# A change to a kernel

A Trainium2 kernel in Tile. Each change is traced through the code before it is run; then its result is given, and at the end why.

## The inputs

From the reference program:

~~~python
D_MODEL = 1024
BATCH = 1
SEQ = 256
DEPTH = 1
HEAD_DIM = 64
MOBA_HEADS = 8
MOBA_BLOCK = 256
MOBA_TOPK = 3
MOBA_Q_CHUNK = 8
DSA_HEADS = 8
DSA_TOPK = 256
DSA_Q_CHUNK = 16
IDX_HEADS = 8
IDX_DIM = 64
MEM_LEN = 256
X_HEADS = 4
X_HEAD_DIM = 128
ROPE_THETA = 10000.0
RMS_EPS = 1e-6
N_BRANCH = 3
MOBA_W = MOBA_HEADS * HEAD_DIM
DSA_W = DSA_HEADS * HEAD_DIM
X_W = X_HEADS * X_HEAD_DIM
IN_SIZES = (MOBA_W, MOBA_W, MOBA_W, MOBA_W, DSA_W, DSA_W, DSA_W, DSA_W,
            IDX_HEADS * IDX_DIM, IDX_DIM, IDX_HEADS, X_W, X_W, N_BRANCH * D_MODEL)
IN_WIDTH = 4 * MOBA_W + 4 * DSA_W + IDX_HEADS * IDX_DIM + IDX_DIM + IDX_HEADS + 2 * X_W + N_BRANCH * D_MODEL
kernel_name = 'hybrid_moba_dsa_xattn_gated_block'
NEG_INF = -jnp.inf
_drawn_inputs = setup_inputs
def setup_inputs(seed: int = 0) -> dict:
    key = jax.random.key(seed)
    ks = jax.random.split(key, 12)
    f32 = jnp.float32
    nrm = lambda k, shape, s: jax.random.normal(k, shape, f32) * s
    return {
        'x': nrm(ks[0], (BATCH, SEQ, D_MODEL), 1.0),
        'mem': nrm(ks[1], (BATCH, MEM_LEN, D_MODEL), 1.0),
        'g_in': 1.0 + nrm(ks[2], (DEPTH, D_MODEL), 0.02),
        'w_in': nrm(ks[3], (DEPTH, D_MODEL, IN_WIDTH), D_MODEL ** -0.5),
        'b_merge': nrm(ks[4], (DEPTH, N_BRANCH * D_MODEL), 0.1),
        'g_mem': 1.0 + nrm(ks[5], (DEPTH, D_MODEL), 0.02),
        'w_mem_kv': nrm(ks[6], (DEPTH, D_MODEL, 2 * X_W), D_MODEL ** -0.5),
        'w_up_moba': nrm(ks[7], (DEPTH, MOBA_W, D_MODEL), MOBA_W ** -0.5),
        'w_up_dsa': nrm(ks[8], (DEPTH, DSA_W, D_MODEL), DSA_W ** -0.5),
        'w_up_cross': nrm(ks[9], (DEPTH, X_W, D_MODEL), X_W ** -0.5),
        'w_out': nrm(ks[10], (DEPTH, D_MODEL, D_MODEL), D_MODEL ** -0.5),
        'g_final': 1.0 + nrm(ks[11], (D_MODEL,), 0.02),
    }
def setup_inputs(seed=0):
    import zlib
    import numpy as np
    out = dict(_drawn_inputs(seed))
    spreads = {}
    factors = {'g_in': 5.924, 'b_merge': 8.0, 'g_mem': 8.0, 'g_final': 2.828}
    for name, (base, spread) in spreads.items():
        noise = np.random.default_rng([zlib.crc32(name.encode()), seed]).standard_normal(out[name].shape)
        drawn = base * np.exp(spread * noise) if base else spread * noise
        out[name] = __import__('jax').numpy.asarray(drawn.astype(out[name].dtype))
    for name, factor in factors.items():
        out[name] = (out[name] * factor).astype(out[name].dtype)
    return out
~~~

## The kernel

This version passes the check below.

~~~python
from collections import defaultdict
from contextlib import ExitStack
import concourse.bass as bass
import concourse.tile as tile
from concourse import mybir
from concourse._compat import with_exitstack
F32 = mybir.dt.float32
F32R = mybir.dt.float32r
AF = mybir.ActivationFunctionType
OP = mybir.AluOpType
AX = mybir.AxisListType
P = 128
S = 256
D = 1024
NK = D // P
NH = 8
HD = 64
XH = 4
TOPK = 64
EPS = 1e-6
NEG = -1e30
TAKEN = -3e38
IN_BLOCKS = [
    ("i0", [(4096, 256), (4672, 8)]),
    ("i1", [(4352, 256), (4608, 64)]),
    ("mq", [(0, 512)]),
    ("mk0", [(512, 256)]),
    ("mk1", [(768, 256)]),
    ("mv", [(1024, 512)]),
    ("dq0", [(2048, 256)]),
    ("dq1", [(2304, 256)]),
    ("dk0", [(2560, 256)]),
    ("dk1", [(2816, 256)]),
    ("dv", [(3072, 512)]),
    ("xq0", [(4680, 256)]),
    ("xq1", [(4936, 256)]),
    ("mg0", [(1536, 256)]),
    ("mg1", [(1792, 256)]),
    ("dg0", [(3584, 256)]),
    ("dg1", [(3840, 256)]),
    ("xg0", [(5192, 256)]),
    ("xg1", [(5448, 256)]),
] + [(f"l{b}{c}", [(5704 + 1024 * b + 256 * c, 256)]) for b in range(3) for c in range(4)]
IN_BLOCKS = [
    (name + suffix, part)
    for name, parts in IN_BLOCKS
    for suffix, part in (
        (("", [(parts[0][0], P)]), ("+", [(parts[0][0] + P, P)]))
        if sum(c for _, c in parts) == 2 * P else (("", parts),)
    )
]
SPLIT_AHEAD = 3
LOAD_AHEAD = 6
WRAW = 4
WARM = 9
HALVED = 2
ORDER = (
    "mk0", "mk1", "dv", "i0", "i1", "xq0", "xq1", "dq0", "dq1", "dk0", "dk1", "xk0", "xk1",
    "xv", "dg0", "mg0", "mg1", "dg1", "xg0", "xg1", "l00", "l10", "u00", "l20", "u10", "u20",
    "l01", "u01", "l21", "l11", "u11", "u21", "l02", "u02", "l03", "l12", "l22", "l23", "u03",
    "u12", "l13", "u13", "u22", "u23",
)
LOAD_ROWS = 2.5
X_STATS = 7
IDX = (27, 28.5, 37)
TURNS = (('mq', 8.5, 14), ('mk', 13, 17), ('dq', 32.5, 35.5), ('dk', 38.5, 41.5))
M_PAIRS = ((20, 23.5), (23, 26), (25.5, 27.5), (27.5, 29.5))
D_PAIRS = ((45.5, 47.5), (47.5, 49), (49.5, 51.5), (53.5, 56))
X_HEADS = (43.5, 46, 48.5, 51)
GATES = 58
MEM = (7, 10.5, 13, 15.5, 23)
def block_places(blocks, nk):
    places, at = {}, 0
    for name, parts in blocks:
        n = sum(c for _, c in parts)
        places[name] = (at, n)
        at += P * nk * n
    return places
class Steps:
    def __init__(self):
        self.steps = []
        self.side = defaultdict(list)
        self.first = {}
        self.end = {}
    def add(self, load, mm):
        self.steps.append((load, mm))
    def at(self, step, fn, *args):
        self.side[step].append((fn, args))
@with_exitstack
def hybrid_layer_kernel(
    ctx: ExitStack,
    tc: tile.TileContext,
    x: bass.AP,
    xT: bass.AP,
    memT: bass.AP,
    x0g: bass.AP,
    w_in: bass.AP,
    w_kv: bass.AP,
    w_up: bass.AP,
    w_out: bass.AP,
    g_final: bass.AP,
    consts: bass.AP,
    out: bass.AP,
):
    nc = tc.nc
    const = ctx.enter_context(tc.tile_pool(name="const", bufs=1))
    raws = ctx.enter_context(tc.tile_pool(name="raws", bufs=4))
    ws = ctx.enter_context(tc.tile_pool(name="ws", bufs=SPLIT_AHEAD + 2))
    work = ctx.enter_context(tc.tile_pool(name="work", bufs=2))
    keep = ctx.enter_context(tc.tile_pool(name="keep", bufs=1))
    psum = ctx.enter_context(tc.tile_pool(name="psum", bufs=1, space=bass.MemoryType.PSUM))
    ctx.enter_context(tc.manual_schedule(engines={mybir.EngineType.PE, mybir.EngineType.Pool}))
    in_places = block_places(IN_BLOCKS, NK)
    plan = Steps()
    at = plan.at
    def k4(nm, dt=F32):
        return keep.tile([P, 4, S], dt, name=nm, tag="t4", bufs=6)
    def v4(nm):
        return keep.tile([P, 4, S], F32, name=nm, tag="v4", bufs=2)
    cst = const.tile([P, 512], F32, name="cst")
    x_first = const.tile([P, S + 2 * NK + 24], F32, name="x_first")
    ones = const.tile([P, P], F32, name="ones")
    eps_t = const.tile([P, 1], F32, name="eps_t")
    tab = const.tile([P, 2, P], F32, name="tab")
    tabT = const.tile([P, 2, S], F32, name="tabT")
    bias_c = const.tile([P, 3 * P], F32, name="bias_c")
    iw = const.tile([P, 2, NH], F32, name="iw")
    rB = const.tile([P, S], F32, name="rB")
    mB = const.tile([P, S], F32, name="mB")
    xs_rstd = const.tile([P, 2], F32, name="xs_rstd")
    ident_r = const.tile([P, P], F32R, name="ident_r")
    x_rstd = const.tile([P, 2], F32, name="x_rstd")
    m_rstd = const.tile([P, 2], F32, name="m_rstd")
    tab0 = cst[:, 0:256].rearrange("p (t c) -> p t c", t=2)
    ident = cst[:, 256:384]
    causal = cst[:, 384:512]
    acts = {}
    def load_act(src_t, gcol, nm, pair):
        if pair == 0:
            acts[nm, "raw"] = raws.tile([P, NK, S], F32, name=f"{nm}T", tag="xr", bufs=1)
            acts[nm] = [
                keep.tile([P, NK, S], F32R, name=f"{nm}{p}", tag=f"{nm}{p}") for p in ("hi", "lo")
            ]
        hi, lo = acts[nm]
        raw = acts[nm, "raw"][:, 2 * pair : 2 * pair + 2, :]
        if nm == "x" and pair == 0:
            nc.sync.dma_start(x_first, x0g)
            load_weights(0, 0)
            nc.sync.dma_start(raw[:, 1, :], src_t[:, 1, :])
            load_weights(0, 1)
        else:
            nc.sync.dma_start(raw, src_t[:, 2 * pair : 2 * pair + 2, :])
        return lambda: split_act(raw, hi, lo, gcol, pair, nm)
    def split_act(raw, hi, lo, gcol, pair, nm):
        for j in range(2):
            k = 2 * pair + j
            g = x_first[:, S + gcol + k : S + gcol + k + 1]
            src = x_first[:, 0:S] if nm == "x" and k == 0 else raw[:, j, :]
            nc.scalar.activation(hi[:, k, :], src, AF.Copy, scale=g)
            nc.vector.scalar_tensor_tensor(
                lo[:, k, :], src, g, hi[:, k, :].bitcast(F32),
                op0=OP.mult, op1=OP.subtract,
            )
        if nm == "e":
            square_sum(raw, nm, pair)
    def square_sum(raw, nm, pair):
        sq = work.tile([P, 2, S], F32, name=f"{nm}sq{pair}", tag=("esq" if pair == 0 else "gate"),
                       bufs=(1 if pair == 0 else 3))
        nc.scalar.activation(sq, raw, AF.Square)
        if pair == 0:
            acts[nm, "sq"] = sq
        else:
            nc.vector.tensor_tensor(acts[nm, "sq"], acts[nm, "sq"], sq, op=OP.add)
    def row_sums(nm):
        ps = psum.tile([P, 512], F32, name=f"{nm}ss", tag="tp", bufs=1)
        for t in range(2):
            for j in range(2):
                nc.tensor.matmul(
                    ps[:, t : t + 1], acts[nm, "sq"][:, j, t * P : (t + 1) * P], ones[:, 0:1],
                    start=j == 0, stop=j == 1,
                )
        return ps[:, 0:2]
    def rsqrt(r, ss, nm):
        v, sd, e = (work.tile([P, 2], F32, name=f"{nm}n{i}", tag=f"n{i}") for i in range(3))
        nc.vector.tensor_scalar(v, ss, 1.0 / D, EPS, op0=OP.mult, op1=OP.add)
        nc.scalar.activation(sd, v, AF.Sqrt)
        nc.vector.reciprocal(r, sd)
        nc.vector.tensor_tensor(e, r, r, op=OP.mult)
        nc.vector.tensor_tensor(e, e, v, op=OP.mult)
        nc.vector.tensor_scalar(e, e, -0.5, 1.5, op0=OP.mult, op1=OP.add)
        nc.vector.tensor_tensor(r, r, e, op=OP.mult)
    loaded, halves = {}, {}
    def load_weights(s, j=None):
        src, off, nk_all, n, k0, nk = plan.steps[s][0]
        if not j:
            loaded[s] = raws.tile([P, nk, n], F32, name=f"w{s}r", tag="wraw", bufs=WRAW)
        a, b = (0, nk) if j is None else (j, j + 1)
        v = bass.AP(
            tensor=src.tensor, offset=src.offset + off + (k0 + a) * n,
            ap=[[nk_all * n, P], [1, (b - a) * n]],
        )
        nc.sync.dma_start(loaded[s][:, a:b, :].rearrange("p k n -> p (k n)"), v)
    def split_weights(s):
        raw = loaded.pop(s)
        shape = list(raw.shape)
        hi = ws.tile(shape, F32R, name=f"w{s}h", tag="whi")
        lo = ws.tile(shape, F32R, name=f"w{s}l", tag="wlo")
        part = 1 if s < HALVED else shape[1]
        for j in range(0, shape[1], part):
            ks = slice(j, j + part)
            nc.scalar.copy(hi[:, ks, :], raw[:, ks, :])
            nc.vector.tensor_sub(lo[:, ks, :], raw[:, ks, :], hi[:, ks, :].bitcast(F32))
        halves[s] = (hi, lo)
    def product(ps, a, b, first, last):
        (ah, al), (bh, bl) = a, b
        nc.tensor.matmul(ps, ah, bh, start=first, stop=False)
        nc.tensor.matmul(ps, ah, bl, start=False, stop=False)
        nc.tensor.matmul(ps, al, bh, start=False, stop=last)
    accs = {}
    def acc_bank(nm):
        tag, bufs = {"mq1": ("sc", 2), "mk0": ("y", 1)}.get(nm[0:3], ("mm", 4))
        return psum.tile([P, 512], F32, name=f"{nm}ps", tag=tag, bufs=bufs)
    def acc_tiles(nm):
        accs[nm] = [acc_bank(f"{nm}_{t}") for t in range(2)]
    def gemm(nm, act, src, place, nk=NK):
        off, n = place
        plan.first[nm] = len(plan.steps)
        for k0 in range(0, nk, 2):
            def mm(w, half, k0=k0):
                if k0 + half == 0:
                    acc_tiles(nm)
                a = act()
                for kk in (half,):
                    k = k0 + kk
                    for t in range(2):
                        tok = slice(t * P, (t + 1) * P)
                        product(
                            accs[nm][t][:, :n], (a[0](k, tok), a[1](k, tok)),
                            (w[0][:, kk, :], w[1][:, kk, :]), k == 0, k == nk - 1,
                        )
            plan.add((src, off, nk, n, k0, 2), mm)
        plan.end[nm] = len(plan.steps)
    def products_t(ps, w, act, ks, nk, cols):
        a = act()
        for kk, k in enumerate(ks):
            product(
                ps, (w[0][:, kk, cols], w[1][:, kk, cols]),
                (a[0](k, slice(0, S)), a[1](k, slice(0, S))), k == 0, k == nk - 1,
            )
    def gemm_t(nm, act, src, off):
        plan.first[nm] = len(plan.steps)
        for f in range(2):
            def mm(w, half, f=f):
                if f + half == 0:
                    accs[nm] = acc_bank(nm).rearrange("p (f s) -> p f s", f=2)
                products_t(
                    accs[nm][:, f, :], [p[:, 4 * half : 4 * half + 4, :] for p in w],
                    act, range(4 * half, 4 * half + 4), NK, slice(0, P),
                )
            plan.add((src, off + f * P * NK * P, NK, P, 0, NK), mm)
        plan.end[nm] = len(plan.steps)
    def gemm_u(nm, act, src, off):
        plan.first[nm] = len(plan.steps)
        def mm(w, half):
            if half == 0:
                accs[nm] = acc_bank(nm).rearrange("p (f s) -> p f s", f=2)
            products_t(accs[nm][:, half, :], w, act, range(4), 4, slice(half * P, half * P + P))
        plan.add((src, off, 4, 2 * P, 0, 4), mm)
        plan.end[nm] = len(plan.steps)
    def gemm_kv(nm, off):
        for k0 in range(0, NK, 4):
            def mm(w, half, k0=k0):
                if k0 + half == 0:
                    accs[nm] = [acc_bank(f"{nm}_{f}")[:, 0:S] for f in range(2)]
                for f in range(2):
                    products_t(
                        accs[nm][f], [p[:, 2 * half : 2 * half + 2, :] for p in w], act_m,
                        range(k0 + 2 * half, k0 + 2 * half + 2), NK, slice(f * P, f * P + P),
                    )
            plan.add((w_kv, off, NK, 2 * P, k0, 4), mm)
        plan.end[nm] = len(plan.steps)
    def gemm_k(nm, act, src, place):
        off, n = place
        for k0 in range(0, NK, 2):
            def mm(w, half, k0=k0):
                if k0 + half == 0:
                    for hf in range(2):
                        accs[f"{nm}{hf}"] = [acc_bank(f"{nm}{hf}_{f}")[:, 0:S] for f in range(2)]
                for f in range(4):
                    products_t(
                        accs[f"{nm}{f // 2}"][f % 2], [p[:, half : half + 1, :] for p in w],
                        act, (k0 + half,), NK, slice(f * P, f * P + P),
                    )
            plan.add((src, off, NK, n, k0, 2), mm)
    def blocks_of(pair):
        return [lambda k, c, p=p: p[:, k, c] for p in pair]
    def act_x():
        return blocks_of(acts["x"])
    def act_m():
        return blocks_of(acts["e"])
    gated_y, u_split = {}, {}
    gemm("mv", act_x, w_in, in_places["mv"])
    gemm_k("mq", act_x, w_in, in_places["mq"])
    plan.steps = [plan.steps[4 * b + r] for r in range(4) for b in range(2)]
    plan.end.update({"mv": 7, "mq": 8, "mq0": 8, "mq1": 8})
    for nm in ORDER:
        if nm in ("i0", "i1", "dv"):
            gemm(nm, act_x, w_in, in_places[nm])
        elif nm == "xv":
            gemm(nm, act_m, w_kv, (P * NK * 512, 512))
        elif nm[0:2] == "xk":
            gemm_kv(nm, P * NK * 256 * int(nm[2]))
        elif nm[0] == "u":
            b, c = int(nm[1]), int(nm[2])
            gemm_u(nm, lambda b=b: blocks_of(gated_y[b]), w_up, (4 * b + c) * P * 4 * 256)
        else:
            gemm_t(nm, act_x, w_in, in_places[nm][0])
    end = plan.end
    def rope(z, nh, t, r, nm):
        w = nh * HD
        t1 = work.tile([P, 512], F32, name=f"{nm}t1", tag="t1")
        t2 = work.tile([P, 512], F32, name=f"{nm}t2", tag="t2")
        c = tab[:, t, 0:HD].unsqueeze(1).to_broadcast([P, nh, HD])
        s = tab[:, t, HD : 2 * HD].rearrange("p (a d) -> p a d", a=2)
        s = s.unsqueeze(1).to_broadcast([P, nh, 2, HD // 2])
        z3 = z.rearrange("p (h d) -> p h d", h=nh)
        sw = bass.AP(
            tensor=z.tensor, offset=z.offset + HD // 2,
            ap=[list(z.ap[0]), [HD, nh], [-(HD // 2), 2], [1, HD // 2]],
        )
        nc.vector.tensor_tensor(t1[:, :w].rearrange("p (h d) -> p h d", h=nh), z3, c, op=OP.mult)
        nc.vector.tensor_tensor(
            t2[:, :w].rearrange("p (h a d) -> p h a d", h=nh, a=2), sw, s, op=OP.mult
        )
        nc.vector.tensor_tensor(r, t1[:, :w], t2[:, :w], op=OP.add)
    def nat_tile(nm):
        return work.tile([P, 512], F32, name=nm, tag="nat", bufs=3)
    idx = {}
    def idx_evac0():
        for t in range(2):
            idx["nat", t] = nat_tile(f"iq{t}")
            z = accs["i0"][t]
            rope(z[:, 0:256], 4, t, idx["nat", t][:, 0:256], f"i0{t}")
            nc.vector.tensor_scalar(
                iw[:, t, :], z[:, 256:264], x_rstd[:, t : t + 1], float(NH**-0.5),
                op0=OP.mult, op1=OP.mult,
            )
    def idx_evac1():
        for t in range(2):
            z = accs["i1"][t]
            rope(z[:, 0:256], 4, t, idx["nat", t][:, 256:512], f"i1{t}")
            ik = work.tile([P, HD], F32, name=f"ik{t}", tag="ik")
            rope(z[:, 256:320], 1, t, ik, f"ik{t}")
            qs = idx["qs", t] = k4(f"iqs{t}", F32R).rearrange("p a b -> p (a b)").rearrange(
                "p (h d) -> p h d", h=NH
            )
            ks = work.tile([P, 2, P], F32R, name=f"iks{t}", tag="iks")
            q3 = idx["nat", t].rearrange("p (h d) -> p h d", h=NH)
            nc.scalar.copy(qs[:, :, 0:HD], q3)
            nc.vector.tensor_sub(qs[:, :, HD:P], q3, qs[:, :, 0:HD].bitcast(F32))
            nc.scalar.copy(ks[:, 0, 0:HD], ik)
            nc.vector.tensor_sub(ks[:, 0, HD:P], ik, ks[:, 0, 0:HD].bitcast(F32))
            nc.gpsimd.tensor_copy(ks[:, 1, 0:HD], ks[:, 0, HD:P])
            nc.gpsimd.tensor_copy(ks[:, 1, HD:P], ks[:, 0, 0:HD])
            idx["ks", t] = ks
    def idx_transpose(t):
        if t == 0:
            idx["q"] = [k4(f"iqT{j}", F32R) for j in range(2)]
            idx["k"] = keep.tile([P, 2, S], F32R, name="ikT", tag="ikT")
            for nm in ("sel", "acc", "wk"):
                idx[nm] = keep.tile([P, 3 * P], F32, name=nm, tag=nm)
        tok = slice(t * P, (t + 1) * P)
        for j in range(2):
            tp = psum.tile([P, 4, P], F32R, name=f"iqt{t}{j}", tag="sc", bufs=2)
            for g in range(4):
                nc.tensor.transpose(tp[:, g, :], idx["qs", t][:, 4 * j + g, :], ident_r)
            nc.scalar.copy(idx["q"][j][:, :, tok], tp)
        tp = psum.tile([P, 2, S], F32R, name=f"ikt{t}", tag="sc", bufs=2)
        for j in range(2):
            nc.tensor.transpose(tp[:, j, 0:P], idx["ks", t][:, j, :], ident_r)
        nc.vector.tensor_copy(idx["k"][:, :, tok], tp[:, :, 0:P])
    PARTS = ((0, slice(0, P)), (1, slice(P, 3 * P)))
    def scores(tiles, nm, b):
        q, k = ([big[nm + x, p] for p in range(2)] for x in "qk")
        for q0, c, n in ((0, 0, P), (P, P, S)):
            for i, (qp, kp) in enumerate(((0, 0), (0, 1), (1, 0))):
                for e in range(2):
                    own = slice(HD * e, HD * e + HD)
                    nc.tensor.matmul(
                        tiles[e][:, c : c + n], q[qp][own, b, q0 : q0 + P], k[kp][own, b, 0:n],
                        start=i == 0, stop=i == 2,
                    )
    def idx_head(g):
        lg = psum.tile([P, 512], F32, name=f"lg{g}", tag="sc", bufs=2)
        q = idx["q"][g // 4][:, g % 4, :]
        for q0, q1, c, n in ((0, P, 0, P), (P, S, P, S)):
            for j in range(2):
                nc.tensor.matmul(
                    lg[:, c : c + n], q[:, q0:q1], idx["k"][:, j, 0:n], start=j == 0, stop=j == 1
                )
        rl = work.tile([P, 3 * P], F32, name=f"rl{g}", tag="ms")
        nc.scalar.activation(rl, lg[:, : 3 * P], AF.Relu, scale=HD**-0.5)
        acc = idx["acc"]
        for t, c in PARTS:
            nc.vector.scalar_tensor_tensor(
                acc[:, c], rl[:, c], iw[:, t, g : g + 1], (bias_c if g == 0 else acc)[:, c],
                op0=OP.mult, op1=OP.add,
            )
    def idx_round(r):
        src, wk = idx["acc" if r == 0 else "wk"], idx["wk"]
        m8 = [work.tile([P, 8], F32, name=f"m8_{r}{t}", tag="m8", bufs=4) for t in range(2)]
        for t, c in PARTS:
            nc.vector.max(m8[t], src[:, c])
        for t, c in PARTS:
            nc.vector.match_replace(
                out=wk[:, c], in_to_replace=m8[t], in_values=src[:, c], imm_value=TAKEN
            )
    def idx_select():
        sel = idx["sel"]
        nc.vector.tensor_scalar(sel, idx["wk"], TAKEN / 2, NEG, op0=OP.is_gt, op1=OP.mult)
        nc.vector.tensor_add(sel, sel, bias_c)
    big = {}
    def qk_evac(nm, hf):
        if hf == 0:
            big[nm] = k4(f"{nm}T")
        dst, z = big[nm][:, 2 * hf : 2 * hf + 2, :], accs[f"{nm}{hf}"]
        if nm == "mq":
            for f in range(2):
                nc.scalar.copy(dst[:, f, :], z[f])
        else:
            nc.scalar.copy(dst, z)
    def qk_swap(nm):
        sw = work.tile([P, 4, S], F32, name=f"{nm}sw", tag="sw", bufs=1)
        for p in range(0, P, 32):
            nc.sync.dma_start(sw[p : p + 32], big[nm][p ^ 32 : (p ^ 32) + 32])
        big[nm, "sw"] = sw
    def qk_rope(nm):
        q, sw = big[nm], big.pop((nm, "sw"))
        cos, sin = (tabT[:, j, :].unsqueeze(1).to_broadcast([P, 4, S]) for j in range(2))
        nc.vector.tensor_tensor(q, q, cos, op=OP.mult)
        nc.vector.tensor_tensor(sw, sw, sin, op=OP.mult)
        nc.vector.tensor_tensor(q, q, sw, op=OP.add)
    def qk_halves(nm):
        hi, lo = (
            keep.tile([P, 4, S], F32R, name=f"{nm}{p}", tag=f"{nm[1]}{p}") for p in ("hi", "lo")
        )
        nc.scalar.copy(hi, big[nm])
        nc.vector.tensor_sub(lo, big[nm], hi.bitcast(F32))
        big[nm, 0], big[nm, 1] = hi, lo
    def pair_rows(r):
        return r.unsqueeze(1).to_broadcast([P, 2, S])
    def xk_evac(hf):
        if hf == 0:
            big["xk"] = (k4("xkh", F32R), k4("xkl", F32R))
        kh, kl = (p[:, 2 * hf : 2 * hf + 2, :] for p in big["xk"])
        sk = work.tile([P, 2, S], F32, name=f"xk{hf}", tag="nat", bufs=3)
        for f in range(2):
            nc.vector.tensor_tensor(sk[:, f, :], accs[f"xk{hf}"][f], mB, op=OP.mult)
        nc.scalar.copy(kh, sk)
        nc.vector.tensor_sub(kl, sk, kh.bitcast(F32))
    def xq_evac(hf):
        if hf == 0:
            big["xq"] = raws.tile([P, 2, 4, S], F32R, name="xqT", tag="xr", bufs=1)
        z = accs[f"xq{hf}"]
        qh, ql = (big["xq"][:, p, 2 * hf : 2 * hf + 2, :] for p in range(2))
        nc.scalar.copy(qh, z)
        nc.vector.tensor_sub(ql, z, qh.bitcast(F32))
    def xv_evac():
        big["xv"] = [
            k4(nm, F32R).rearrange("p a b -> p (a b)").rearrange("p (t d) -> p t d", t=2)
            for nm in ("xvh", "xvl")
        ]
        for t in range(2):
            z, r = accs["xv"][t], m_rstd[:, t : t + 1]
            vh, vl = (p[:, t, :] for p in big["xv"])
            nc.scalar.activation(vh, z, AF.Copy, scale=r)
            nc.vector.scalar_tensor_tensor(
                vl, z, r, vh.bitcast(F32), op0=OP.mult, op1=OP.subtract
            )
    def v_evac(nm, rstd):
        big[nm] = v4(f"{nm}N").rearrange("p a b -> p (a b)").rearrange("p (t d) -> p t d", t=2)
        for t in range(2):
            nc.scalar.activation(big[nm][:, t, :], accs[nm][t], AF.Copy, scale=rstd[:, t : t + 1])
    prs = {}
    def self_scores(nm, b, bias):
        tiles = [
            psum.tile([P, 512], F32, name=f"{nm}sc{2 * b + e}", tag="sc", bufs=2) for e in range(2)
        ]
        scores(tiles, nm, b)
        for hd, sc in zip((2 * b, 2 * b + 1), tiles):
            ms = work.tile([P, 3 * P], F32, name=f"{nm}ms{hd}", tag="ms")
            st = work.tile([P, 6], F32, name=f"{nm}st{hd}", tag="st", bufs=4)
            pr = work.tile([P, 4 * P], F32, name=f"{nm}pr{hd}", tag="pr", bufs=4)
            for t, c in PARTS:
                nc.vector.tensor_tensor_reduce(
                    out=ms[:, c], in0=sc[:, c], in1=bias()[:, c], op0=OP.add, op1=OP.min,
                    scale=-(HD**-0.5), scalar=3e38, accum_out=st[:, t : t + 1],
                )
                big["last_exp"] = nc.scalar.activation(
                    pr[:, c], ms[:, c], AF.Exp, bias=st[:, t : t + 1], scale=-1.0,
                    accum_out=st[:, 2 + t : 3 + t],
                )
            prs[nm, hd] = (pr, st)
    def self_scale(nm, hd):
        pr, st = prs[nm, hd]
        nc.vector.reciprocal(st[:, 4:6], st[:, 2:4])
        for t, c in PARTS:
            nc.gpsimd.tensor_scalar_mul(pr[:, c], pr[:, c], st[:, 4 + t : 5 + t])
    def self_transpose(nm, hd):
        pr, _ = prs[nm, hd]
        tp = psum.tile([P, 512], F32, name=f"{nm}pt{hd}", tag="tp", bufs=1)
        for q in range(3):
            nc.tensor.transpose(tp[:, q * P : (q + 1) * P], pr[:, q * P : (q + 1) * P], ident)
        pt = work.tile([P, 4 * P], F32, name=f"{nm}ps{hd}", tag="pt")
        nc.scalar.copy(pt[:, 0 : 3 * P], tp[:, 0 : 3 * P])
        prs[nm, hd] = pt
    def self_values(nm, hd):
        pt, v = prs.pop((nm, hd)), big[nm + "v"]
        b, r0 = hd // 2, HD * (hd % 2)
        if hd == 0:
            big[nm + "y"] = k4(f"{nm}yT")
        if hd % 2 == 0:
            big[nm + "ya"] = psum.tile([P, 512], F32, name=f"{nm}ya{b}", tag="y", bufs=1)
        ya = big[nm + "ya"]
        vc = slice(hd * HD, (hd + 1) * HD)
        nc.tensor.matmul(ya[r0 : r0 + HD, 0:S], v[:, 0, vc], pt[:, 0:S], start=True, stop=False)
        nc.tensor.matmul(
            ya[r0 : r0 + HD, P:S], v[:, 1, vc], pt[:, S : 3 * P], start=False, stop=True
        )
        if hd % 2:
            nc.vector.tensor_copy(big[nm + "y"][:, b, :], ya[:, 0:S])
    def cross_scores(hd):
        sc = psum.tile([P, 2, S], F32, name=f"xsc{hd}", tag="sc", bufs=2)
        kT = [p[:, hd, :] for p in big["xk"]]
        for t in range(2):
            tok = slice(t * P, (t + 1) * P)
            product(sc[:, t, :], [big["xq"][:, p, hd, tok] for p in range(2)], kT, True, True)
        st = work.tile([P, 6], F32, name=f"xst{hd}", tag="st", bufs=4)
        nc.vector.tensor_reduce(st[:, 0:2], sc, axis=AX.X, op=OP.max, negate=True)
        nc.vector.tensor_tensor(st[:, 0:2], st[:, 0:2], xs_rstd, op=OP.mult)
        pr = work.tile([P, 4 * P], F32, name=f"xpr{hd}", tag="pr", bufs=4)
        pr3 = pr.rearrange("p (t c) -> p t c", t=2)
        for t in range(2):
            big["last_exp"] = nc.scalar.activation(
                pr3[:, t, :], sc[:, t, :], AF.Exp, bias=st[:, t : t + 1],
                scale=xs_rstd[:, t : t + 1], accum_out=st[:, 2 + t : 3 + t],
            )
        prs["x", hd] = (pr3, st)
    def cross_scale(hd):
        pr, st = prs["x", hd]
        nc.vector.reciprocal(st[:, 4:6], st[:, 2:4])
        for t in range(2):
            nc.gpsimd.tensor_scalar_mul(pr[:, t, :], pr[:, t, :], st[:, 4 + t : 5 + t])
    def cross_transpose(hd):
        pr, _ = prs["x", hd]
        tp = psum.tile([P, 512], F32, name=f"xpt{hd}", tag="tp", bufs=1)
        for k in range(2):
            for t in range(2):
                c = k * S + t * P
                nc.tensor.transpose(tp[:, c : c + P], pr[:, t, k * P : (k + 1) * P], ident)
        ph = work.tile([P, 2, S], F32R, name=f"xph{hd}", tag="pt")
        pl = work.tile([P, 2, S], F32R, name=f"xpl{hd}", tag="gate", bufs=3)
        tp3 = tp.rearrange("p (k c) -> p k c", k=2)
        nc.scalar.copy(ph, tp3)
        nc.vector.tensor_sub(pl, tp3, ph.bitcast(F32))
        prs["x", hd] = (ph, pl)
    def cross_values(hd):
        pt = prs.pop(("x", hd))
        if hd == 0:
            big["xy"] = v4("yxT")
        ya = psum.tile([P, 512], F32, name=f"xya{hd}", tag="y", bufs=1)
        fs = slice(hd * P, (hd + 1) * P)
        for k in range(2):
            product(
                ya[:, 0:S], [p[:, k, fs] for p in big["xv"]], [p[:, k, :] for p in pt],
                k == 0, k == 1,
            )
        nc.vector.tensor_copy(big["xy"][:, hd, :], ya[:, 0:S])
    def gate_norm(nm, hf):
        zn = work.tile([P, 2, S], F32, name=f"{nm}zn{hf}", tag="nat", bufs=3)
        nc.vector.tensor_tensor(zn, accs[f"{nm}{hf}"], pair_rows(rB), op=OP.mult)
        big[nm, hf] = zn
    def gate_apply(nm, b, hf, yT):
        if hf == 0:
            gated_y[b] = (k4(f"{nm}yh", F32R), k4(f"{nm}yl", F32R))
        yh, yl = gated_y[b]
        zn = big.pop((nm, hf))
        fs = slice(2 * hf, 2 * hf + 2)
        sg = work.tile([P, 2, S], F32, name=f"{nm}sg{hf}", tag="t2")
        with tc.issue_after(big["last_exp"].ins):
            nc.scalar.activation(sg, zn, AF.Sigmoid)
        nc.gpsimd.tensor_tensor(zn, zn, big[yT][:, fs, :], op=OP.mult)
        nc.vector.tensor_tensor(sg, sg, zn, op=OP.mult)
        nc.scalar.copy(yh[:, fs, :], sg)
        nc.vector.tensor_sub(yl[:, fs, :], sg, yh[:, fs, :].bitcast(F32))
    gts = {}
    def logit_evac(b, c):
        z = accs[f"l{b}{c}"]
        gt = work.tile([P, 2, S], F32, name=f"gt{b}{c}", tag="gate", bufs=3)
        nc.vector.tensor_tensor(gt, z, pair_rows(rB), op=OP.mult)
        for f in range(2):
            j = S + 2 * NK + 8 * b + 2 * c + f
            nc.scalar.activation(gt[:, f, :], gt[:, f, :], AF.Sigmoid, bias=x_first[:, j : j + 1])
        gts[b, c] = gt
        if (b, c) == (2, 3):
            nc.scalar.activation(ss[:, 7:8], gt[:, 1, 0:1], AF.Sqrt)
    def up_evac(b, c):
        gt, z = gts.pop((b, c)), accs[f"u{b}{c}"]
        if (b, c) == (0, 0):
            big["u"] = keep.tile([P, NK, S], F32, name="u", tag="ehi")
        u = big["u"][:, 2 * c : 2 * c + 2, :]
        nc.vector.tensor_tensor(u if b == 0 else gt, z, gt, op=OP.mult)
        if b:
            adder = nc.vector if (b, c) == (2, 3) else nc.gpsimd
            adder.tensor_tensor(u, u, gt, op=OP.add)
    def u_halves(c):
        us = k4(f"us{c}", F32R)
        u = big["u"][:, 2 * c : 2 * c + 2, :]
        nc.scalar.copy(us[:, 0:2, :], u)
        nc.vector.tensor_sub(us[:, 2:4, :], u, us[:, 0:2, :].bitcast(F32))
        u_split[c] = us
    ss = const.tile([P, 8], F32, name="ss")
    def load_tail():
        big["gf"] = gf = work.tile([P, D], F32, name="gf", tag="sw", bufs=1)
        nc.sync.dma_start(
            gf, bass.AP(tensor=g_final.tensor, offset=g_final.offset, ap=[[0, P], [1, D]])
        )
        big["xn"] = keep.tile([P, 2, D], F32, name="xn", tag="elo")
        for t in range(2):
            nc.sync.dma_start(big["xn"][:, t, :], x[t * P : (t + 1) * P, :])
    def out_acc(c, t, lo, hi):
        if lo and ("o", c, t) not in accs:
            accs["o", c, t] = psum.tile([P, 512], F32, name=f"o{c}{t}h", tag="sc", bufs=2)
        return accs["o", c, t][:, 0 : hi - lo] if lo else accs[f"o{c}"][t][:, lo:hi]
    def out_piece(c, t, q, w, lo, hi):
        us = u_split[q]
        tok = slice(t * P, (t + 1) * P)
        for kk in range(2):
            product(
                out_acc(c, t, lo, hi), (us[:, kk, tok], us[:, 2 + kk, tok]),
                (w[0][:, kk, lo:hi], w[1][:, kk, lo:hi]),
                q + kk == 0, (q, kk) == (3, 1),
            )
    def out_evac(c, t, lo, hi, col):
        xs = big["xn"][:, t, c * 512 + lo : c * 512 + hi]
        nc.vector.tensor_add(xs, out_acc(c, t, lo, hi), xs)
        junk = work.tile([P, 512], F32, name=f"junk{t}{c}{lo}", tag="t1")
        nc.scalar.activation(
            junk[:, 0 : hi - lo], xs, AF.Square, accum_out=ss[:, 4 * t + col : 4 * t + col + 1]
        )
        if c == 0:
            nc.gpsimd.tensor_tensor(xs, xs, big["gf"][:, 0:512], op=OP.mult)
    def out_partial(t, n):
        part = ss[:, 4 * t + 3 : 4 * t + 4]
        nc.vector.tensor_reduce(part, ss[:, 4 * t : 4 * t + n], axis=AX.X, op=OP.add)
        nc.vector.tensor_scalar(part, part, 1.0 / D, EPS, op0=OP.mult, op1=OP.add)
    def out_norm(t, n):
        fs = work.tile([P, 2], F32, name=f"fs{t}", tag="fs")
        nc.scalar.activation(
            fs[:, 1:2], ss[:, 4 * t + n : 4 * t + n + 1], AF.Sqrt,
            bias=ss[:, 4 * t + 3 : 4 * t + 4], scale=1.0 / D,
        )
        nc.vector.reciprocal(fs[:, 0:1], fs[:, 1:2])
        rows = out[t * P : (t + 1) * P, :]
        x0, x1 = (big["xn"][:, t, c * 512 : (c + 1) * 512] for c in range(2))
        nc.scalar.activation(x0, x0, AF.Copy, scale=fs[:, 0:1])
        nc.vector.scalar_tensor_tensor(
            x1, x1, fs[:, 0:1], big["gf"][:, 512:1024], op0=OP.mult, op1=OP.mult
        )
        nc.scalar.dma_start(rows[:, 0:512], x0)
        nc.sync.dma_start(rows[:, 512:1024], x1)
    def out_place(c, q):
        return (w_out, c * P * NK * 512, NK, 512, 2 * q, 2)
    for c in range(2):
        for q in range(2):
            def mm(w, half, c=c, q=q):
                if q + half == 0:
                    acc_tiles(f"o{c}")
                for lo, hi in ((0, 256), (256, 512)) if (c, half) == (1, 1) else ((0, 512),):
                    out_piece(c, half, q, w, lo, hi)
            plan.add(out_place(c, q), mm)
    tail_w = {}
    for c in range(2):
        for q in range(2, 4):
            def mm(w, half, c=c, q=q):
                if half:
                    return
                tail_w[c, q] = w
                out_piece(c, 0, q, w, 0, 512)
                if q == 3:
                    out_evac(c, 0, 0, 512, c)
                    if c == 0:
                        out_partial(0, 1)
                if (c, q) != (1, 3):
                    return
                out_norm(0, 1)
                for lo, hi, cc, col in ((0, 512, 0, 0), (0, 256, 1, 1), (256, 512, 1, 2)):
                    for q2 in range(2, 4):
                        out_piece(cc, 1, q2, tail_w[cc, q2], lo, hi)
                    out_evac(cc, 1, lo, hi, col)
                    if col == 1:
                        out_partial(1, 2)
                out_norm(1, 2)
            plan.add(out_place(c, q), mm)
    at(end["i0"], idx_evac0)
    at(end["i1"], idx_evac1)
    for t in range(2):
        at(IDX[0] + t, idx_transpose, t)
    for g in range(NH):
        at(IDX[1] + g / 2, idx_head, g)
    for r in range(TOPK // 8):
        at(IDX[2] + r, idx_round, r)
    at(IDX[2] + TOPK // 8, idx_select)
    for nm, swap, turn in TURNS:
        for hf in range(2):
            at(end[f"{nm}{hf}"], qk_evac, nm, hf)
        at(swap, qk_swap, nm)
        at(turn, qk_rope, nm)
        at(turn + 0.5, qk_halves, nm)
    at(end["mq"] + 0.5, v_evac, "mv", x_rstd)
    at(end["dv"], v_evac, "dv", x_rstd)
    def attend(nm, starts, bias):
        for b, (s0, s1) in enumerate(starts):
            at(s0, self_scores, nm, b, bias)
            for e in range(2):
                at(s0 + 0.5 + 0.5 * e, self_scale, nm, 2 * b + e)
                at(s1 + e, self_transpose, nm, 2 * b + e)
                at(s1 + 1 + e, self_values, nm, 2 * b + e)
    attend("m", M_PAIRS, lambda: bias_c)
    attend("d", D_PAIRS, lambda: idx["sel"])
    x_rows = []
    def load_rows():
        for t in range(2):
            rows = keep.tile([P, 4, S], F32, name=f"x_rows{t}", tag=("khi", "klo")[t])
            rows = rows.rearrange("p a b -> p (a b)")
            nc.sync.dma_start(rows, x[t * P : (t + 1) * P, :])
            x_rows.append(rows)
    def start_stats():
        sums = work.tile([P, 2], F32, name="xss", tag="xss", bufs=1)
        for t in range(2):
            junk = work.tile([P, D], F32, name=f"xjunk{t}", tag="sw", bufs=1)
            nc.scalar.activation(junk, x_rows[t], AF.Square, accum_out=sums[:, t : t + 1])
        rsqrt(x_rstd, sums, "x")
        nc.vector.tensor_scalar_mul(xs_rstd, x_rstd, float(P**-0.5))
        nc.vector.tensor_copy(ident_r, ident)
        for t in range(2):
            nc.vector.tensor_scalar_mul(tab[:, t, :], tab0[:, t, :], x_rstd[:, t : t + 1])
    def make_bias():
        nc.gpsimd.memset(bias_c[:, P : 2 * P], 0.0)
        nc.gpsimd.tensor_copy(bias_c[:, 0:P], causal)
        nc.gpsimd.tensor_copy(bias_c[:, 2 * P : 3 * P], causal)
    def rstd_rows(rstd, dst, nm):
        tp = psum.tile([P, 512], F32, name=f"{nm}t", tag="tp", bufs=1)
        for t in range(2):
            nc.tensor.transpose(
                tp[:, t * P : (t + 1) * P], rstd[:, t : t + 1].to_broadcast([P, P]), ident
            )
        nc.vector.tensor_copy(dst, tp[:, 0:S])
    at(LOAD_ROWS, load_rows)
    at(X_STATS, start_stats)
    at(X_STATS, make_bias)
    at(X_STATS + 2, rstd_rows, x_rstd, rB, "rB")
    at(
        X_STATS + 2.5, nc.vector.tensor_tensor, tabT, tabT,
        rB.unsqueeze(1).to_broadcast([P, 2, S]), OP.mult,
    )
    mem_split = {}
    def mem_load(pair):
        mem_split[pair] = load_act(memT, NK, "e", pair)
    for pair, s0 in enumerate(MEM[0:4]):
        at(s0, mem_load, pair)
        at(s0 + 3, lambda p=pair: mem_split[p]())
    def mem_stats():
        rsqrt(m_rstd, row_sums("e"), "e")
    at(MEM[4], mem_stats)
    at(MEM[4] + 2, rstd_rows, m_rstd, mB, "mB")
    for hf in range(2):
        at(end[f"xk{hf}"], xk_evac, hf)
        at(end[f"xq{hf}"], xq_evac, hf)
    at(end["xv"], xv_evac)
    for hd, h0 in enumerate(X_HEADS):
        at(h0, cross_scores, hd)
        at(h0 + 0.5, cross_scale, hd)
        at(h0 + 2, cross_transpose, hd)
        at(h0 + 3.5, cross_values, hd)
    for b, nm in enumerate(("mg", "dg", "xg")):
        for hf in range(2):
            e = end[f"{nm}{hf}"]
            at(e, gate_norm, nm, hf)
            at(max(e + 1, GATES + 2 * b + hf), gate_apply, nm, b, hf, nm[0] + "y")
        for c in range(4):
            at(end[f"l{b}{c}"], logit_evac, b, c)
            at(end[f"u{b}{c}"], up_evac, b, c)
    for c in range(4):
        at(end[f"u2{c}"] + 0.5, u_halves, c)
    at(end["u01"], load_tail)
    nc.vector.memset(ones, 1.0)
    nc.vector.memset(eps_t, EPS)
    nc.scalar.copy(ss[:, 3:4], eps_t)
    n = len(plan.steps)
    warm = psum.tile([P, 512], F32, name="warm", tag="tp", bufs=1)
    for _ in range(WARM):
        nc.tensor.matmul(warm[:, 0:P], ones, ones, start=True, stop=True)
    first = [load_act(xT, 0, "x", 0)]
    for s in range(1, LOAD_AHEAD):
        if s < HALVED:
            load_weights(s, 0)
            load_weights(s, 1)
        else:
            load_weights(s)
        if s in (1, 3, 5):
            first.append(load_act(xT, 0, "x", len(first)))
    for s in range(-SPLIT_AHEAD, n):
        p, rest = divmod(s + SPLIT_AHEAD, 2)
        if p < 4 and not rest:
            first[p]()
        if s == 1:
            nc.sync.dma_start(cst, consts[:, 0:512])
            nc.sync.dma_start(tabT.rearrange("p t c -> p (t c)"), consts[:, 512:1024])
        for fn, args in plan.side.pop(s, []):
            fn(*args)
        if LOAD_AHEAD <= s + LOAD_AHEAD < n:
            load_weights(s + LOAD_AHEAD)
        if s + SPLIT_AHEAD < n:
            split_weights(s + SPLIT_AHEAD)
        if s >= 0:
            w = halves.pop(s)
            plan.steps[s][1](w, 0)
            for fn, args in plan.side.pop(s + 0.5, []):
                fn(*args)
            plan.steps[s][1](w, 1)
    assert not plan.side
def kernel(x, mem, g_in, w_in, b_merge, g_mem, w_mem_kv, w_up_moba, w_up_dsa, w_up_cross, w_out,
           g_final):
    import numpy as np
    import concourse.bacc as bacc
    from concourse.bass_utils import run_bass_kernel_spmd
    def rows(w):
        return np.asarray(w).reshape(-1, P, w.shape[-1]).transpose(1, 0, 2)
    def blocks(w, parts):
        r = rows(w)
        return [
            np.concatenate([r[:, :, a : a + n] for a, n in p], axis=2).reshape(-1) for p in parts
        ]
    quarters = [[(256 * c, 256)] for c in range(4)]
    halves = [[(0, 512)], [(512, 512)]]
    inv = np.power(10000.0, -np.arange(32) * (2.0 / 64))
    ang = np.arange(S)[:, None] * inv[None, :]
    cos, sin = np.cos(ang), np.sin(ang)
    tab = np.concatenate([cos, cos, -sin, sin], axis=1).astype(np.float32)
    consts = np.zeros((P, 1024), np.float32)
    consts[:, 0:256] = tab.reshape(2, P, P).transpose(1, 0, 2).reshape(P, 256)
    half = np.tile(np.concatenate([-sin.T, sin.T]), (2, 1))
    consts[:, 512:1024] = np.concatenate([np.tile(cos.T, (4, 1)), half], axis=1)
    consts[:, 256:384] = np.eye(P, dtype=np.float32)
    consts[:, 384:512] = np.where(np.arange(P)[None, :] > np.arange(P)[:, None], NEG, 0.0)
    x0, m0 = np.asarray(x)[0], np.asarray(mem)[0]
    arrays = {
        "x": x0,
        "xT": rows(x0.T),
        "memT": rows(m0.T),
        "x0g": np.concatenate(
            [x0.T[0:P], np.asarray(g_in)[0].reshape(NK, P).T, np.asarray(g_mem)[0].reshape(NK, P).T,
             np.asarray(b_merge)[0].reshape(3 * NK, P).T],
            axis=1,
        ),
        "w_in": np.concatenate(blocks(np.asarray(w_in)[0], [p for _, p in IN_BLOCKS])),
        "w_kv": np.concatenate(
            blocks(np.asarray(w_mem_kv)[0], [[(0, 256)], [(256, 256)], [(512, 512)]])
        ),
        "w_up": np.concatenate(
            [b for w in (w_up_moba, w_up_dsa, w_up_cross) for b in blocks(np.asarray(w)[0], quarters)]
        ),
        "w_out": np.concatenate(blocks(np.asarray(w_out)[0], halves)),
        "g_final": np.asarray(g_final),
        "consts": consts,
    }
    arrays = {n: np.ascontiguousarray(a) for n, a in arrays.items()}
    nc = bacc.Bacc("TRN2", target_bir_lowering=False, num_devices=1)
    args = [
        nc.dram_tensor(n, a.shape, mybir.dt.from_np(a.dtype), kind="ExternalInput").ap()
        for n, a in arrays.items()
    ]
    args.append(nc.dram_tensor("out", (S, D), F32, kind="ExternalOutput").ap())
    with tile.TileContext(nc) as tc:
        hybrid_layer_kernel(tc, *args)
    r = run_bass_kernel_spmd(nc, [arrays], core_ids=[0])
    return r.results[0]["out"].reshape(1, S, D)
~~~

## The check

Each version is built for the chip and then run in the instruction-level simulator with its race detector on. The run must end, and the outputs must be finite and agree with the reference within bounds. A version can fail by a data race, a semaphore race, a deadlock, NaN or inf, wrong values, a read of memory that it has not written, or a refusal by the build. The simulator fills memory that was never written with NaN and refuses most reads of bytes that still belong to an earlier tile. Tile gives a tile its slot at its first write; tiles of one tag take their slots in the order in which the code first writes them, while other ready work may be reordered; a deadlock over slots is found when the kernel is built.

## Change 1, to the kernel above

~~~diff
--- before.py
+++ after.py
@@ -64,6 +64,7 @@
 X_STATS = 7
 IDX = (27, 28.5, 37)
 TURNS = (('mq', 8.5, 14), ('mk', 13, 17), ('dq', 32.5, 35.5), ('dk', 38.5, 41.5))
+DV_HALVES = 36
 M_PAIRS = ((20, 23.5), (23, 26), (25.5, 27.5), (27.5, 29.5))
 D_PAIRS = ((45.5, 47.5), (47.5, 49), (49.5, 51.5), (53.5, 56))
 X_HEADS = (43.5, 46, 48.5, 51)
@@ -115,8 +116,6 @@
     at = plan.at
     def k4(nm, dt=F32):
         return keep.tile([P, 4, S], dt, name=nm, tag="t4", bufs=6)
-    def v4(nm):
-        return keep.tile([P, 4, S], F32, name=nm, tag="v4", bufs=2)
     cst = const.tile([P, 512], F32, name="cst")
     x_first = const.tile([P, S + 2 * NK + 24], F32, name="x_first")
     ones = const.tile([P, P], F32, name="ones")
@@ -164,8 +163,8 @@
         if nm == "e":
             square_sum(raw, nm, pair)
     def square_sum(raw, nm, pair):
-        sq = work.tile([P, 2, S], F32, name=f"{nm}sq{pair}", tag=("esq" if pair == 0 else "gate"),
-                       bufs=(1 if pair == 0 else 3))
+        sq = work.tile([P, 2, S], F32, name=f"{nm}sq{pair}", tag=("nat" if pair == 0 else "gate"),
+                       bufs=3)
         nc.scalar.activation(sq, raw, AF.Square)
         if pair == 0:
             acts[nm, "sq"] = sq
@@ -477,10 +476,29 @@
             nc.vector.scalar_tensor_tensor(
                 vl, z, r, vh.bitcast(F32), op0=OP.mult, op1=OP.subtract
             )
-    def v_evac(nm, rstd):
-        big[nm] = v4(f"{nm}N").rearrange("p a b -> p (a b)").rearrange("p (t d) -> p t d", t=2)
-        for t in range(2):
-            nc.scalar.activation(big[nm][:, t, :], accs[nm][t], AF.Copy, scale=rstd[:, t : t + 1])
+    def v_tiles(nm):
+        big[nm + "v"] = [
+            keep.tile([P, 2, 512], F32R, name=f"{nm}v{p}", tag=f"v{p}") for p in ("hi", "lo")
+        ]
+        return big[nm + "v"]
+    def v_evac():
+        vh, vl = v_tiles("m")
+        for t in range(2):
+            z, r = accs["mv"][t], x_rstd[:, t : t + 1]
+            nc.scalar.activation(vh[:, t, :], z, AF.Copy, scale=r)
+            nc.vector.scalar_tensor_tensor(
+                vl[:, t, :], z, r, vh[:, t, :].bitcast(F32), op0=OP.mult, op1=OP.subtract
+            )
+    def v_keep():
+        big["dvN"] = keep.tile([P, 2, 512], F32, name="dvN", tag="dvN")
+        for t in range(2):
+            nc.scalar.activation(
+                big["dvN"][:, t, :], accs["dv"][t], AF.Copy, scale=x_rstd[:, t : t + 1]
+            )
+    def v_halves():
+        vh, vl = v_tiles("d")
+        nc.scalar.copy(vh, big["dvN"])
+        nc.vector.tensor_sub(vl, big["dvN"], vh.bitcast(F32))
     prs = {}
     def self_scores(nm, b, bias):
         tiles = [
@@ -490,7 +508,7 @@
         for hd, sc in zip((2 * b, 2 * b + 1), tiles):
             ms = work.tile([P, 3 * P], F32, name=f"{nm}ms{hd}", tag="ms")
             st = work.tile([P, 6], F32, name=f"{nm}st{hd}", tag="st", bufs=4)
-            pr = work.tile([P, 4 * P], F32, name=f"{nm}pr{hd}", tag="pr", bufs=4)
+            pr = work.tile([P, 4 * P], F32, name=f"{nm}pr{hd}", tag="pr", bufs=3)
             for t, c in PARTS:
                 nc.vector.tensor_tensor_reduce(
                     out=ms[:, c], in0=sc[:, c], in1=bias()[:, c], op0=OP.add, op1=OP.min,
@@ -506,29 +524,37 @@
         nc.vector.reciprocal(st[:, 4:6], st[:, 2:4])
         for t, c in PARTS:
             nc.gpsimd.tensor_scalar_mul(pr[:, c], pr[:, c], st[:, 4 + t : 5 + t])
+    def pt_tiles(nm):
+        return [
+            work.tile([P, 2, 3 * P], F32R, name=f"{nm}{p}", tag=f"pt{p}", bufs=1) for p in "hl"
+        ]
     def self_transpose(nm, hd):
-        pr, _ = prs[nm, hd]
-        tp = psum.tile([P, 512], F32, name=f"{nm}pt{hd}", tag="tp", bufs=1)
+        pr, _ = prs.pop((nm, hd))
+        b, e = hd // 2, hd % 2
+        if e == 0:
+            prs[nm, "t", b] = pt_tiles(f"{nm}pt{b}")
+        ph, pl = (p[:, e, :] for p in prs[nm, "t", b])
+        tp = psum.tile([P, 512], F32, name=f"{nm}tp{hd}", tag="tp", bufs=1)
         for q in range(3):
             nc.tensor.transpose(tp[:, q * P : (q + 1) * P], pr[:, q * P : (q + 1) * P], ident)
-        pt = work.tile([P, 4 * P], F32, name=f"{nm}ps{hd}", tag="pt")
-        nc.scalar.copy(pt[:, 0 : 3 * P], tp[:, 0 : 3 * P])
-        prs[nm, hd] = pt
-    def self_values(nm, hd):
-        pt, v = prs.pop((nm, hd)), big[nm + "v"]
-        b, r0 = hd // 2, HD * (hd % 2)
-        if hd == 0:
+        nc.scalar.copy(ph, tp[:, 0 : 3 * P])
+        nc.vector.tensor_sub(pl, tp[:, 0 : 3 * P], ph.bitcast(F32))
+    def self_values(nm, b):
+        ph, pl = prs.pop((nm, "t", b))
+        vh, vl = big[nm + "v"]
+        if b == 0:
             big[nm + "y"] = k4(f"{nm}yT")
-        if hd % 2 == 0:
-            big[nm + "ya"] = psum.tile([P, 512], F32, name=f"{nm}ya{b}", tag="y", bufs=1)
-        ya = big[nm + "ya"]
-        vc = slice(hd * HD, (hd + 1) * HD)
-        nc.tensor.matmul(ya[r0 : r0 + HD, 0:S], v[:, 0, vc], pt[:, 0:S], start=True, stop=False)
-        nc.tensor.matmul(
-            ya[r0 : r0 + HD, P:S], v[:, 1, vc], pt[:, S : 3 * P], start=False, stop=True
-        )
-        if hd % 2:
-            nc.vector.tensor_copy(big[nm + "y"][:, b, :], ya[:, 0:S])
+        ya = psum.tile([P, 512], F32, name=f"{nm}ya{b}", tag="y", bufs=1)
+        ya = ya.rearrange("p (e q) -> p e q", e=2)
+        fs = slice(b * P, (b + 1) * P)
+        for k, o, c in ((0, slice(0, S), slice(0, S)), (1, slice(P, S), slice(S, 3 * P))):
+            product(
+                ya[:, :, o], (vh[:, k, fs], vl[:, k, fs]), (ph[:, :, c], pl[:, :, c]),
+                k == 0, k == 1,
+            )
+        for e in range(2):
+            own = slice(HD * e, HD * e + HD)
+            nc.scalar.copy(big[nm + "y"][own, b, :], ya[own, e, :])
     def cross_scores(hd):
         sc = psum.tile([P, 2, S], F32, name=f"xsc{hd}", tag="sc", bufs=2)
         kT = [p[:, hd, :] for p in big["xk"]]
@@ -538,7 +564,7 @@
         st = work.tile([P, 6], F32, name=f"xst{hd}", tag="st", bufs=4)
         nc.vector.tensor_reduce(st[:, 0:2], sc, axis=AX.X, op=OP.max, negate=True)
         nc.vector.tensor_tensor(st[:, 0:2], st[:, 0:2], xs_rstd, op=OP.mult)
-        pr = work.tile([P, 4 * P], F32, name=f"xpr{hd}", tag="pr", bufs=4)
+        pr = work.tile([P, 4 * P], F32, name=f"xpr{hd}", tag="pr", bufs=3)
         pr3 = pr.rearrange("p (t c) -> p t c", t=2)
         for t in range(2):
             big["last_exp"] = nc.scalar.activation(
@@ -558,8 +584,7 @@
             for t in range(2):
                 c = k * S + t * P
                 nc.tensor.transpose(tp[:, c : c + P], pr[:, t, k * P : (k + 1) * P], ident)
-        ph = work.tile([P, 2, S], F32R, name=f"xph{hd}", tag="pt")
-        pl = work.tile([P, 2, S], F32R, name=f"xpl{hd}", tag="gate", bufs=3)
+        ph, pl = (p[:, :, 0:S] for p in pt_tiles(f"xp{hd}"))
         tp3 = tp.rearrange("p (k c) -> p k c", k=2)
         nc.scalar.copy(ph, tp3)
         nc.vector.tensor_sub(pl, tp3, ph.bitcast(F32))
@@ -567,7 +592,7 @@
     def cross_values(hd):
         pt = prs.pop(("x", hd))
         if hd == 0:
-            big["xy"] = v4("yxT")
+            big["xy"] = keep.tile([P, NK, S], F32, name="yxT", tag="elo")
         ya = psum.tile([P, 512], F32, name=f"xya{hd}", tag="y", bufs=1)
         fs = slice(hd * P, (hd + 1) * P)
         for k in range(2):
@@ -717,15 +742,16 @@
         at(swap, qk_swap, nm)
         at(turn, qk_rope, nm)
         at(turn + 0.5, qk_halves, nm)
-    at(end["mq"] + 0.5, v_evac, "mv", x_rstd)
-    at(end["dv"], v_evac, "dv", x_rstd)
+    at(end["mq"] + 0.5, v_evac)
+    at(end["dv"], v_keep)
+    at(DV_HALVES, v_halves)
     def attend(nm, starts, bias):
         for b, (s0, s1) in enumerate(starts):
             at(s0, self_scores, nm, b, bias)
             for e in range(2):
                 at(s0 + 0.5 + 0.5 * e, self_scale, nm, 2 * b + e)
                 at(s1 + e, self_transpose, nm, 2 * b + e)
-                at(s1 + 1 + e, self_values, nm, 2 * b + e)
+            at(s1 + 1.5, self_values, nm, b)
     attend("m", M_PAIRS, lambda: bias_c)
     attend("d", D_PAIRS, lambda: idx["sel"])
     x_rows = []
~~~

### Trace

1. Hunks.
- `DV_HALVES = 36`: new step.
- `v4` removed: tag "v4".
- `square_sum`: `esq0` moves from "esq" to "nat" (3 slots).
- `v_tiles`, `v_evac`, `v_keep`, `v_halves`: tags "vhi", "vlo", "dvN" in `keep`, 1 slot each.
- `self_scores`: "pr" 4 to 3 slots.
- `pt_tiles`, `self_transpose`: tags "pth", "ptl", F32R [P,2,384], 1 slot each, shared by a head pair.
- `self_values`: per pair, F32R products into "y" viewed [P,2,256], ScalarE evacuation.
- `cross_scores`: "pr" 3 slots.
- `cross_transpose`: uses "pth", "ptl".
- `cross_values`: `xy` on "elo".
- Schedule: `v_evac` 8.5, `v_keep`, `v_halves` 36, `self_values` at s1+1.5.

2. Step numbers. mv and mq fill 0-7. Ends: mk0 10, mk1 12, dv 16, i0 20, i1 24, xq0 26, xq1 28, dq0 30, dq1 32, dk0 34, dk1 36, xk0 38, xk1 40, xv 44, dg0 46, mg0 48, mg1 50, dg1 52, xg0 54, xg1 56. `IN_BLOCKS` sums for i0 (264) and i1 (320) are not 256, so they stay whole and take 4 steps each.

3. SBUF per partition, KiB. Removed: v4 8, esq 2, pt 2×2 = 4, one pr slot 2; total 16. Added: vhi 4, vlo 4, dvN 4, pth 3, ptl 3; total 18. Growth is 2.
New total in bytes:
- const: 2048+1184+512+32+1024+2048+1536+64+1024+1024+32+512+32+32+32 = 11136.
- raws: xr 8192, wraw 4×4096; 24576.
- ws: 2×5×4096 = 40960.
- work: nat 6144, gate 6144, t1 4096, t2 4096, ik 512, iks 2048, ms 3072, m8 128, sw 4096, st 128, pr 6144, pth+ptl 6144, n0-n2 192, fs 64, xss 32; 43040.
- keep: t4 24576, x/e hi/lo 32768, ikT 2048, sel/acc/wk 4608, q/k hi/lo 16384, vhi/vlo/dvN 12288; 92672.
Sum: 212384. The Trainium skill, "SBUF — State Buffer", gives about 208 KiB usable, 212992 bytes. The margin is 608 bytes; it fits narrowly, and the figure is approximate.

4. Tag "nat". `esq0` is written at step 10 (`s0 + 3`), updated at 13.5, 16, 18.5, and last read by `row_sums` at 23. `iq0`, `iq1` are written at 20 and read until 24. Three tiles are live on three slots. The next, `xk0`, comes at 38. The count holds exactly.

5. Tags "vhi"/"vlo". `mvhi` is written at 8.5, after `start_stats` at 7 produced `x_rstd`. Its last reader is `self_values("m", 3)` at 29.5+1.5 = 31. `v_halves` at 36 takes the slot afterwards, reading `dvN` written at 16. The first d reader is at 49. Both writers output F32R and read `hi` via bitcast, from PSUM with a single PSUM input. Closed.

6. Tag "elo". The memory `lo` is last read by the xv gemm, steps 40-43. `yxT` is first written at 43.5+3.5 = 47, heads 0-3 fill [:, 0:4, :], and `gate_apply` reads only fs 0:2 and 2:4, at 62 and 63. `xn` takes the slot at end["u01"]: l00 58, l10 60, u00 61, l20 63, u10 64, u20 65, l01 67, u01 68. 68 follows 63. No unwritten half is read.

7. Tag "pr", MoBA. Side work at one step runs in registration order: pair b before pair b+1. Is a slot free for each write?
- 20: pr0, pr1. Live 2.
- 23: `self_scores` b1 emits all score matmuls into two "sc" tiles, then pr2 (third slot) and pr3 (fourth tile).
- pr0 is released by its transposes at 23.5, pr1 at 24.5.
The Exp writing pr3 on ScalarE therefore waits for PE transposes of pr0, which come later in program order. Those transposes need pr0 scaled (20.5, Pool), the "tp" bank, and every earlier PE instruction, since `manual_schedule` covers PE and Pool.

8. What lies ahead of them on PE? At step 23 side order is: attend b0 items at 23 (none), `self_scores` b1, then `mem_stats` with `row_sums` into `ess`, tag "tp". Then the i1 matmuls of half 0, whose weights were split at step 20. `row_sums` needs `esq0` (18.5). `ess` is released by the first `tensor_scalar` of `rsqrt` on VectorE. VectorE and ScalarE are outside the manual set, so ready work passes the blocked Exp. Ahead on VectorE are the reduces into `ms2`, `ms3` (2 slots, earlier tiles released by Exps of 20), which do not wait on pr. So `ess` frees, transposes of pr0 run, pr3 is written. On Pool, scale of head 2 at 23.5 and head 3 at 24 wait on their Exps. This trip resolves provided ScalarE reordering or independence holds; no PE item before 23.5 needs ScalarE work queued after the blocked Exp.

9. Next trips. 24.5 frees pr1. 25: values b0. 25.5: registration order puts nothing of b1 at 25.5, so scores b2 writes pr4 (slot of pr1) and pr5, which needs pr2, transposed at 26. PE between: step 25 half 1 (weights split at 22). The transposes need "tp": `mBt` at 25, released by a VectorE copy. Resolves. 27: pr3 transposed. 27.5: values b1, transpose of head 4 (b2, registered before b3), then scores b3: live pr5, pr6, pr7. Three slots suffice.

10. Tag "pth"/"ptl", MoBA. b0: written 23.5, 24.5, read 25. b1: 26, 27, read 27.5. b2: 27.5, after values b1 in order; 28.5; read 29. b3: 29.5, 30.5, read 31. Never two live.

11. The same tag, DSA and cross. Cross transposes at 45.5, 48, 50.5, 53; cross values at 47, 49.5, 52, 54.5. DSA transposes at 47.5/48.5, 49/50, 51.5/52.5, 56/57; values at 49, 50.5, 53, 57.5.
- xp0: written 45.5, read 47. Clean.
- dpt0: first written 47.5, second half 48.5, read at 49.
- xp1: written at 48, while dpt0 holds the only slot until 49.
The copy into xp1 waits for the PE matmuls of values d b0 at 49. Those need dpt0[:,1,:], copied from `dtp1`, transposed at 48.5 into tag "tp", `bufs=1`. That bank is held by `xpt1`, written by PE at 48, earlier in PE order and earlier in the tag's write order. `xpt1` is released only after `nc.scalar.copy(ph, tp3)` and the `tensor_sub`, which write xp1. The cycle: xp1 waits for dpt0's release, which waits for `dtp1`, which waits for `xpt1`'s release, which waits for xp1. Reordering on other engines cannot break it, because tiles of one tag are written in code order.

12. Later overlaps: dpt1 at 49 precedes cross values 1 at 49.5; dpt2 at 51.5 precedes cross values 2 at 52. Both add overlap, behind the first cycle.

13. `self_values` products. The first matmul has `start=True` over all 512 columns, M = 128. The Trainium skill, "PSUM — Partial Sum Buffer", states that later matmuls add where the bit is set. k=1 adds onto columns 128-255 and 384-511. Head e sits at `ya[own, e, :]`, same partitions on both sides of the copy. The values are right. The skill does not say whether the builder accepts the strided 3-D output.

14. Forecast. Space fits narrowly and the 3-D matmul operands are only a possible refusal. The slot cycle of step 11 over "pth"/"ptl" and "tp" holds on every schedule and should be found at build as a deadlock.

Verdict before the run: it deadlocks (chance of passing: 4 in 100).

### Result

The version deadlocked.

~~~text
DeadlockException: Deadlock detected!
Tile xn_3066 (needed by I-3067, InstDMACopy from kernel.py::655) is waiting for a slot of tag 'elo' of pool 'keep' (bufs=1); all of that tag's slots are held by yxT_2057.
Tile xp1h_2140 (needed by I-2142, InstTensorCopy from kernel.py::589) is waiting for a slot of tag 'pth' of pool 'work' (bufs=1); all of that tag's slots are held by dpt0h_2084.
Tile w53h_2299 (needed by I-2301, InstTensorCopy from kernel.py::210) is waiting for a slot of tag 'whi' of pool 'ws' (bufs=5); all of that tag's slots are held by w48h_1937, w49h_2022, w50h_2068, w51h_2148, w52h_2222.
Tile dtp1_2165 (needed by I-2166, InstMatmult from kernel.py::539) is waiting for a slot of tag 'tp' of pool 'psum' (bufs=1); all of that tag's slots are held by xpt1_2135.
Tile w57r_2362 (needed by I-2363, InstDMACopy from kernel.py::201) is waiting for a slot of tag 'wraw' of pool 'raws' (bufs=4); all of that tag's slots are held by w53r_2066, w54r_2146, w55r_2220, w56r_2297.
If the tiles on a line above must be live at the same time, raise bufs= for their tag or give some of them another tag.
  line 911, in kernel: with tile.TileContext(nc) as tc:
~~~

## Trying a fix

Step 11 found it. The "pth" line is xp1h held out by dpt0h at `bufs=1`; the "tp" line is dtp1 held out by xpt1. These close the loop. The "elo", "whi" and "wraw" lines wait behind it. Cross heads need slots apart from the DSA pairs.

~~~diff
--- before.py
+++ after.py
@@ -585,5 +585,7 @@
                 c = k * S + t * P
                 nc.tensor.transpose(tp[:, c : c + P], pr[:, t, k * P : (k + 1) * P], ident)
-        ph, pl = (p[:, :, 0:S] for p in pt_tiles(f"xp{hd}"))
+        ph, pl = (
+            work.tile([P, 2, S], F32R, name=f"xp{p}{hd}", tag="gate", bufs=3) for p in "hl"
+        )
         tp3 = tp.rearrange("p (k c) -> p k c", k=2)
         nc.scalar.copy(ph, tp3)
~~~

Cross heads live at 45.5-47, 48-49.5, 50.5-52 and 53-54.5, two tiles each, on three "gate" slots idle from the memory squares until l00 at 58. DSA pairs alone never overlap on "pth" and "ptl". Space does not grow. The risk is "pr" with 3 slots: dpr3 waits for the transpose at 48 and dpr5 for the one at 50, and neither wait closes a loop. The untested values of the 3-D products remain. Chance of passing: 84 in 100.

The patched version passed the check.

The run confirms the patch in build and simulator; the patched version was not run on a chip. It cures the cycle: cross heads and DSA pairs no longer wait on each other for "pth" and "ptl". The three "pr" slots and the 3-D products passed with it. It gives up only the cross heads' share of `pt_tiles`. Tag "t2", two slots unused between the ropes and `gate_apply`, is another place, not run.

## Why change 1 failed

The rule, from the check's description and the message: a tile gets its slot at its first write, in code order per tag, and a full tag blocks it.

In the original, `xph` used "pt" with two slots, holding one head each, and at 48.5 `self_values` of head 0 preceded the transpose of head 1.

On a chip. The build stops while the instructions are being ordered, so no program exists and nothing reaches a chip.

The trace in hindsight. Step 11 decided it and named both tags of the cycle; its times recount correctly.

Step 5 is false in one clause: "Both writers output F32R and read `hi` via bitcast, from PSUM". `v_halves` reads `big["dvN"]`, an SBUF tile of `keep`; of the two writers of "vhi" and "vlo", only `v_evac` reads PSUM.

Step 8 rested on ScalarE and VectorE work being reordered; step 13 left the strided 3-D matmul output open.

The patched version settles these for the build and simulator: three "pr" slots suffice, the 3-D operands are accepted, and the same 212384 bytes fit. The overlaps of step 12 came from the same shared tags and are absent from the patched version; whether they deadlock alone is not run.

To carry over. When a change puts interleaved streams on one tag, takes slots from a tag, or lengthens a tile's life across several steps, list each tile's first write and last read by step. Where more tiles would be live than the tag has slots, a write waits. That wait is harmless unless the release of a slot depends in turn on the waiting write, for example because that write must first free a slot of another full tag, such as a PSUM transpose bank, that the current holder still needs.
